# A change to a kernel

A Trainium2 kernel in Tile. Each change is traced through the code before it is run; then its result is given, and at the end why.

## The inputs

From the reference program:

~~~python
D_MODEL = 1024
BATCH = 1
SEQ = 256
DEPTH = 2
N_EVEN = (DEPTH + 1) // 2
N_ODD = DEPTH // 2
ALPHA = (2.0 * DEPTH) ** 0.25
BETA = (8.0 * DEPTH) ** -0.25
LN_EPS = 1e-5
POOL_WINDOWS = (2, 4, 8, 16)
POOL_GROUPS = len(POOL_WINDOWS)
POOL_CH = D_MODEL // 8
POOL_WIDTH = POOL_GROUPS * POOL_CH
HEAD_DIM = 64
N_Q_HEADS = D_MODEL // 128
N_KV_HEADS = 2
Q_GROUP = N_Q_HEADS // N_KV_HEADS
ATTN_WIDTH = N_Q_HEADS * HEAD_DIM
KV_WIDTH = N_KV_HEADS * HEAD_DIM
WINDOW = 128
BLOCK = 128
EVEN_IN = POOL_WIDTH + ATTN_WIDTH + 2 * KV_WIDTH
EVEN_MIX = POOL_WIDTH + ATTN_WIDTH
CHUNK = 128
SG_WIDTH = D_MODEL
SG_GROUPS = 8
SG_CH = SG_WIDTH // SG_GROUPS
D_FF = ((8 * D_MODEL // 3 + 127) // 128) * 128
N_EXPERTS = 8
TOP_K = 2
D_FF_EXPERT = 7 * D_MODEL // 2
kernel_name = "hybrid_pool_swa_gmlp_moe_deepnorm_adaln"
_first_inputs = setup_inputs
_narrow_inputs = setup_inputs
~~~

The reference program's inputs, by name, type and shape:

~~~text
x: float32 [1, 256, 1024]
c: float32 [1, 1024]
ada_w: float32 [2, 1024, 6144]
ada_b: float32 [2, 6144]
ln_g: float32 [2, 2, 1024]
ln_b: float32 [2, 2, 1024]
ev_w_in: float32 [1, 1024, 1280]
ev_pool_w: float32 [1, 4, 128, 128]
ev_pool_scale: float32 [1, 512]
ev_sink: float32 [1, 8]
ev_w_out: float32 [1, 1024, 1024]
od_w_in: float32 [1, 1024, 2048]
od_sg_ln_g: float32 [1, 1024]
od_sg_ln_b: float32 [1, 1024]
od_w_s: float32 [1, 8, 128, 128]
od_b_s: float32 [1, 8, 128]
od_w_out: float32 [1, 1024, 1024]
ffn_w_gate: float32 [1, 1024, 2816]
ffn_w_up: float32 [1, 1024, 2816]
ffn_w_down: float32 [1, 2816, 1024]
moe_w_router: float32 [1, 1024, 8]
moe_w_gate: float32 [1, 8, 1024, 3584]
moe_w_up: float32 [1, 8, 1024, 3584]
moe_w_down: float32 [1, 8, 3584, 1024]
~~~

## The kernel

This version passes the check below. Parts that the changes do not touch are left out, as marked.

~~~python
import math
import concourse.bass as bass
from concourse import masks, mybir
F32 = mybir.dt.float32
F32R = mybir.dt.float32r
I32 = mybir.dt.int32
AF = mybir.ActivationFunctionType
ALU = mybir.AluOpType
AX = mybir.AxisListType
P = 128
D = 1024
KD = D // P
S = 256
NT = S // P
ALPHA = (2.0 * 2) ** 0.25
EPS = 1e-5
DFF = 2816
NFB = DFF // P
FE = 3584
NFE = FE // 512
NE = 8
WINDOWS = (2, 4, 8, 16)
BIG = 1e33
def trunk(tc, x, c, ada_w, ada_b, ln_g, ln_b, ev_w_in, ev_pool_w, ev_pool_scale, ev_sink, ev_w_out,
          od_w_in, od_sg_ln_g, od_sg_ln_b, od_w_s, od_b_s, od_w_out, ffn_w_gate, ffn_w_up, ffn_w_down,
          moe_w_router, moe_w_gate, moe_w_up, moe_w_down, out):
    nc = tc.nc
    V, A, G, T = nc.vector, nc.scalar, nc.gpsimd, nc.tensor
    PSUM = bass.MemoryType.PSUM
    from contextlib import ExitStack
    es = ExitStack()
    ENG = mybir.EngineType
    es.enter_context(tc.manual_schedule(engines={ENG.SP}))
    in_order = es.enter_context(ExitStack())
    in_order.enter_context(tc.manual_schedule(engines={ENG.DVE, ENG.PE, ENG.Activation, ENG.Pool}))
    pool = lambda name, bufs, **kw: es.enter_context(tc.tile_pool(name=name, bufs=bufs, **kw))
    NW = 30
    ROOM = 5
    wp = pool("wp", NW)
    cst = pool("cst", 1)
    t4 = pool("t4", 2)
    sml = pool("sml", 2)
    w_in0 = ev_w_in[0]
    w_out0 = ev_w_out[0]
    def cols(w, c0, n, k0=0, nk=KD):
        return w[k0 * P:(k0 + nk) * P, c0:c0 + n].rearrange("(k p) n -> p k n", p=P)
    def rows(w, r0, nr=2):
        return w[r0:r0 + nr * P, :].rearrange("(k p) n -> p k n", p=P)
    def wtile(dt, name):
        return wp.tile([P, 1024], dt, tag="w", name=name)
    class Stream:
        AHEAD = 8
        AGE = 3
        def __init__(self):
            self.halves = []
            self.units = []
            self.made = 0
            self.ready = 0
            self.parts = {}
            self.raw = {}
            self.loaded = 0
            self.live = 0
            self.eager = False
            self.beats = 0
            self.todo = []
            self.gets = 0
            self.late = []
            self.ends = []
        def add(self, src, on_g=False, n=2):
            k = src.shape[1] // n
            self.units.append(range(len(self.halves), len(self.halves) + n))
            for i in range(n):
                self.halves.append((src[:, i * k:(i + 1) * k], on_g))
        def load(self):
            src, _ = self.halves[self.loaded]
            raw = wtile(F32, "raw").rearrange("p (k n) -> p k n", k=src.shape[1])
            nc.sync.dma_start(raw, src)
            self.raw[self.loaded] = raw
            self.loaded += 1
            self.live += 1
        def fill(self, room=ROOM):
            while self.live < NW - room and self.loaded < len(self.halves):
                self.load()
        def advance(self, n=1, lo=None):
            for _ in range(n):
                self.step(lo)
        def step(self, lo):
            if self.loaded == self.made:
                self.load()
            i = self.made
            self.made += 1
            raw = self.raw.pop(i)
            _, on_g = self.halves[i]
            if callable(on_g):
                on_g(raw)
                self.live -= 1
            else:
                self.ready += 1
                hi, lo_ = (wtile(F32R, n).rearrange("p (k n) -> p k n", k=raw.shape[1]) for n in ("hi", "lo"))
                A.activation(hi, raw, AF.Copy)
                (lo or (G if on_g else V)).tensor_tensor(lo_, raw, hi, op=ALU.subtract)
                self.parts[i] = hi, lo_
                self.live += 1
            if self.eager:
                self.fill()
        def prefetch(self):
            while self.ready < self.AHEAD and self.made < self.ends[0] and self.live < NW - 1:
                self.advance()
        def phase_end(self):
            self.ends.append(len(self.halves))
        def ensure(self, i):
            while self.made < i:
                self.advance()
            self.flush()
        def finish(self, n):
            for _ in range(n):
                self.late.pop(0)[1]()
        def flush(self, age=0):
            while self.late and self.late[0][0] + age <= self.gets:
                self.late.pop(0)[1]()
        def soon(self, n, fn):
            self.todo.append((self.beats + n, fn))
        def beat(self):
            self.beats += 1
            due = [fn for at, fn in self.todo if at <= self.beats]
            self.todo = [it for it in self.todo if it[0] > self.beats]
            for fn in due:
                fn()
        def get(self):
            unit = self.units[self.gets]
            self.gets += 1
            self.flush(self.AGE)
            for i in unit:
                while i not in self.parts:
                    self.advance()
                hi, lo = self.parts.pop(i)
                self.ready -= 1
                self.prefetch()
                for kk in range(hi.shape[1]):
                    yield hi[:, kk, :], lo[:, kk, :]
                self.live -= 2
                if self.eager:
                    self.fill()
                self.beat()
    st = Stream()
    mod = {}
    ada_end = {}
    def add_ada(l, j, spread=0, start=False, on_pe=()):
        part, c0 = divmod(j, 2)
        acc = {}
        def colsum(w, v):
            ps, i = acc["ps"], acc["n"]
            acc["n"] += 1
            for b in range(4):
                T.matmul(ps[:, i * 4 + b:i * 4 + b + 1], lhsT=w[:, b * P:(b + 1) * P], rhs=v, start=True, stop=True)
        def begin():
            if start:
                acc["ps"], acc["n"] = psum_a[0](), 0
            if len(st.late) > 2:
                st.late.pop(0)[1]()
            a = acc["a"] = accp[0].tile([P, 512], F32, tag="acc", name="acc", bufs=3)
            if part in (2, 5):
                for b in range(4):
                    r = l * 48 + j * 4 + b
                    G.tensor_scalar(a[:, b * P:(b + 1) * P], adab_rows, ident[:, r:r + 1], None, op0=ALU.mult)
        def work(h, raw):
# ... lines 167 to 169 left out
            for kk in range(2):
                k = h * 2 + kk
                w, v = raw[:, kk, :], cond[:, k:k + 1]
                if k in on_pe:
                    colsum(w, v)
                elif k >= KD - spread:
                    A.activation(w, w, AF.Copy, scale=v)
                    G.tensor_tensor(a, w, a, op=ALU.add)
                elif k == 0 and part not in (2, 5):
                    V.tensor_scalar(a, w, v, None, op0=ALU.mult)
                else:
                    V.scalar_tensor_tensor(a, w, v, a, op0=ALU.mult, op1=ALU.add)
            if h == 3:
                st.late.append((st.gets, finish))
        def finish():
            if part in (2, 5):
                ps = psum_a[0]()
                if c0 == 0:
                    mod[l, part] = t4.tile([P, D], F32, tag="gt", name="gt")
                T.matmul(ps, lhsT=ones, rhs=acc["a"], start=True, stop=True)
                A.activation(mod[l, part][:, c0 * 512:(c0 + 1) * 512], ps, AF.Copy, bias=1.0)
                return
            if c0 == 0:
                mod[l, part] = cst.tile([P, KD], F32, name=f"mod{l}{part}")
            if start:
                colsum(acc["a"], ones[:, 0:1])
                ps = sml.tile([P, 4], F32, tag="cols", name="cols")
                V.tensor_reduce(ps, acc["ps"][:, 0:4 * acc["n"]].rearrange("p (i b) -> p b i", b=4), op=ALU.add, axis=AX.X)
            else:
                ps = psum_a[0]()
                tr = accp[0].tile([P, 512], F32, tag="acct", name="acct", bufs=1)
                V.transpose(tr, acc["a"])
                quad = sml.tile([P, 4, 4], F32, tag="quad", name="quad")
                V.tensor_reduce(quad, tr.rearrange("p (m q b) -> p m q b", q=4, b=32), op=ALU.add, axis=AX.X)
                for q in range(4):
                    T.matmul(ps[q * 32:q * 32 + 32, 0:4], lhsT=fold32, rhs=quad[:, :, q], start=True, stop=True)
            bc = adab[:, l * 48 + j * 4:l * 48 + j * 4 + 4]
            V.scalar_tensor_tensor(mod[l, part][:, c0 * 4:c0 * 4 + 4], ps[:, 0:4], float(part in (1, 4)), bc,
                                   op0=ALU.add, op1=ALU.add)
        v = ada_w[l].rearrange("(p k) n -> p k n", k=KD)
        for h in range(4):
            st.halves.append((v[:, h * 2:h * 2 + 2, j * 512:(j + 1) * 512], lambda raw, h=h: work(h, raw)))
        ada_end[l, j] = len(st.halves)
    for q in range(2):
        add_ada(0, q, start=True, on_pe=() if q else (2, 5))
        add_ada(0, 2 + q, start=True, on_pe=() if q else (2, 5))
        w = [cols(w_in0, 1024, 256, q * 4, 4), cols(w_in0, 512, 512, q * 4, 4)]
        for i in (1, 0) if q == 0 else (0, 1):
            st.add(w[i], n=i + 1)
        st.add(cols(w_in0, 0, 512, q * 4, 4))
    st.add(rows(w_out0, 0))
    for j in (4, 5, 6, 7):
        add_ada(0, j, spread=4)
    for j in range(1, 4):
        st.add(rows(w_out0, j * 256))
    for j in (8, 9):
        add_ada(0, j, spread=2)
    st.phase_end()
    ADA = (0, 1, 1, 1, 2, 1, 1, 2, 1, 1, 1)
    rest = [(0, 10), (0, 11)] + [(1, j) for j in range(12)]
    for g in range(NFB // 2 + 1):
        if g < NFB // 2:
            st.add(cols(ffn_w_gate[0], g * 256, 256))
            st.add(cols(ffn_w_up[0], g * 256, 256))
            for _ in range(ADA[g]):
                add_ada(*rest.pop(0))
        if g:
            st.add(rows(ffn_w_down[0], g * 256 - 256), True)
    st.phase_end()
    for nh in range(2):
        for k0 in (0, 4):
            st.add(cols(od_w_in[0], D + nh * 512, 512, k0, 4))
    for j in range(4):
        st.add(cols(od_w_in[0], j * 256, 256))
        if rest:
            add_ada(*rest.pop(0))
    for j in range(4):
        st.add(rows(od_w_out[0], j * 256))
    assert not rest
    st.phase_end()
    def gu_units(e, f):
        for w in (moe_w_gate, moe_w_up):
            for k0 in (0, 4):
                st.add(cols(w[0, e], f * 512, 512, k0, 4))
    def d_units(e, f):
        for j in range(2):
            st.add(rows(moe_w_down[0, e], f * 512 + j * 256))
    steps = [(e, f) for e in range(NE) for f in range(NFE)]
    for i, (e, f) in enumerate(steps):
# ... lines 259 to 264 left out
    def mm3(ps, l, r, start, stop):
        T.matmul(ps, lhsT=l[0], rhs=r[0], start=start, stop=False)
        T.matmul(ps, lhsT=l[0], rhs=r[1], start=False, stop=False)
        last_mm[0] = T.matmul(ps, lhsT=l[1], rhs=r[0], start=False, stop=stop).ins
    ct = cst.tile([P, KD], F32, name="ct")
    A.dma_start(ct, c.rearrange("o (p k) -> p (o k)", k=KD))
    adab_rows = cst.tile([P, P], F32, name="adab_rows")
    V.memset(adab_rows, 0.0)
    A.dma_start(adab_rows[0:96, :], ada_b.rearrange("l (j p) -> (l j) p", p=P))
    cond = cst.tile([P, KD], F32, name="cond")
    A.activation(cond, ct, AF.Silu)
    ident = cst.tile([P, P], F32, name="ident")
    masks.make_identity(nc, ident)
    ones = cst.tile([P, P], F32, name="ones")
    V.memset(ones, 1.0)
    fold32 = cst.tile([P, 32], F32, name="fold32")
    V.tensor_reduce(fold32, ident.rearrange("p (q a) -> p a q", q=4), op=ALU.add, axis=AX.X)
    mhalf = cst.tile([P, 1], F32, name="mhalf")
    V.memset(mhalf, -0.5)
    NR = 32 + 32 + 4
    colt = cst.tile([P, NR], F32, name="colt")
    adab = cst.tile([P, 96], F32, name="adab")
    lncol = lambda i, l, j: colt[:, i * 32 + (l * 2 + j) * 8: i * 32 + (l * 2 + j) * 8 + 8]
    def bcast_row(row_ap, tag):
        bt = t4.tile([P, D], F32, tag=tag, name=tag, bufs=1)
        G.dma_start(bt, row_ap.to_broadcast([P, D]))
        return bt
    psum_a = [None]
    accp = [None]
    def fold(ml, part, l, j, name):
        st.ensure(ada_end[ml, part * 2 + 3])
        sh, sc = mod[ml, part], mod[ml, part + 1]
        sa = cst.tile([P, KD], F32, name=name + "sa")
        sb = cst.tile([P, KD], F32, name=name + "sb")
        G.tensor_tensor(sa, lncol(0, l, j), sc, op=ALU.mult)
        G.tensor_tensor(sb, lncol(1, l, j), sc, op=ALU.mult)
        G.tensor_tensor(sb, sb, sh, op=ALU.add)
        return sa, sb
    def layer_norm_stats(src, nch=2):
        s6 = sml.tile([P, nch, 6], F32, tag="s6", name="s6")
        for i in range(nch):
            V.bn_stats(s6[:, i, :], src[:, i * 512:(i + 1) * 512])
        mv = sml.tile([P, 2], F32, tag="mv", name="mv")
        V.bn_aggr(mv, s6)
        return rstd_of(mv)
    last_pow = [None]
    def rstd_of(mv):
        ve = sml.tile([P, 1], F32, tag="ve", name="ve")
        V.tensor_scalar(ve, mv[:, 1:2], EPS, None, op0=ALU.add)
        rs = sml.tile([P, 1], F32, tag="rs", name="rs")
        last_pow[0] = G.tensor_tensor(rs, ve, mhalf, op=ALU.pow).ins
        return mv[:, 0:1], rs
    def at_once(stages):
        for _ in stages:
            pass
    xt = [t4.tile([P, D], F32, tag="x", name=f"x{t}") for t in range(NT)]
    with ExitStack() as ph:
        ppool = lambda name, bufs, **kw: ph.enter_context(tc.tile_pool(name=name, bufs=bufs, **kw))
        t8 = ppool("t8", 4)
        accp[0] = ppool("accp", 1)
        hp = ppool("hp", 2)
        psy = ppool("psy", 4, space=PSUM)
        psa = ppool("psa", 4, space=PSUM)
        def hi_lo(dst_hi, dst_lo, src):
            a = A.activation(dst_hi, src, AF.Copy).ins
            return a, V.tensor_tensor(dst_lo, src, dst_hi, op=ALU.subtract).ins
        def sl2(pair, f):
            return tuple(f(p_) for p_ in pair)
        consts = t4.tile([P, 4, S], F32, tag="lng", name="consts", bufs=1)
        attn = t4.tile([P, 4, S], F32, tag="gt", name="attn")
# ... lines 335 to 337 left out
        for t in range(NT):
            n0, d0 = negd[t], dist[t]
            G.iota(n0, pattern=[[1, S]], base=-t * P, channel_multiplier=-1, allow_small_or_imprecise_dtypes=True)
            G.tensor_scalar(d0, n0, -1.0, None, op0=ALU.mult)
            V.tensor_tensor(d0, d0, n0, op=ALU.max)
            G.tensor_scalar(n0, d0, 128.0, -BIG, op0=ALU.is_gt, op1=ALU.mult)
            G.tensor_tensor(n0, n0, d0, op=ALU.subtract)
        bank = lambda: psa.tile([P, 512], F32, tag="a", name="bank")
        bank_y = lambda: psy.tile([P, 512], F32, tag="y", name="bank_y")
        sums = bank_y()
        ada_banks = (sums[:, i * 16:i * 16 + 16] for i in range(4))
        psum_a[0] = lambda: next(ada_banks)
        hh = t8.tile([P, KD, S], F32R, tag="t8", name="hh")
        hl = t8.tile([P, KD, S], F32R, tag="t8", name="hl")
        h = (hh, hl)
        def load_x(q):
            for t in range(NT):
                nc.sync.dma_start(xt[t][:, q * 512:q * 512 + 512], x[0, t * P:(t + 1) * P, q * 512:q * 512 + 512])
        def x_T(t, q):
            tp = bank().rearrange("p (k n) -> p k n", k=4)
            for k in range(4):
                T.transpose(tp[:, k, :], xt[t][:, (q * 4 + k) * P:(q * 4 + k + 1) * P], ident)
            return tp
        def modulate_x(src, q):
            hf = [hp.tile([P, 4, P], F32, tag="hf", name="hf") for _ in range(NT)]
            for k in range(4):
                kk = q * 4 + k
                sh, sc = mod[0, 0][:, kk:kk + 1], mod[0, 1][:, kk:kk + 1]
                A.activation(hf[0][:, k, :], src[0][:, k, :], AF.Identity, scale=sc, bias=sh)
                V.tensor_scalar(hf[1][:, k, :], src[1][:, k, :], sc, sh, op0=ALU.mult, op1=ALU.add)
            for t in range(NT):
                hi_lo(hh[:, q * 4:q * 4 + 4, t * P:(t + 1) * P], hl[:, q * 4:q * 4 + 4, t * P:(t + 1) * P], hf[t])
        psq = [bank_y().rearrange("p (j s) -> p j s", j=2) for i in range(2)]
        pskv = bank_y().rearrange("p (t n) -> p t n", t=2)
        psp = [bank() for t in range(NT)]
        def warm(n):
            for _ in range(n):
                T.matmul(sums[:, P:2 * P], lhsT=ones, rhs=ident, start=True, stop=True)
        def q_half(q):
            for k, w in enumerate(st.get()):
                kk = q * 4 + k
                for j in range(4):
                    mm3(psq[j // 2][:, j % 2, :], sl2(w, lambda a: a[:, j * P:(j + 1) * P]), sl2(h, lambda a: a[:, kk, :]),
                        kk == 0 and j % 2 == 0, kk == KD - 1 and j % 2 == 1)
        def kv_half(q):
            for k, w in enumerate(st.get()):
                kk = q * 4 + k
                for t in range(NT):
                    mm3(pskv[:, t, :], sl2(h, lambda a: a[:, kk, t * P:(t + 1) * P]), w, kk == 0 and t == 0, kk == KD - 1 and t == NT - 1)
        def pool_half(q):
            for k, w in enumerate(st.get()):
                kk = q * 4 + k
                for t in range(NT):
                    mm3(psp[t], sl2(h, lambda a: a[:, kk, t * P:(t + 1) * P]), w, kk == 0, kk == KD - 1)
                if k == 1:
                    yield
        sc = [None] * NT
        sms = [None] * NT
        def scores(t, banks):
            s_t = t8.tile([P, 2048], F32, tag="t8", name="scores").rearrange("p (h s) -> p h s", h=8)
            for j0 in (0, 2):
                ps = [banks[j0 // 2]().rearrange("p (j s) -> p j s", j=2) for b in range(2)]
                for j in range(2):
                    for b in range(2):
                        T.matmul(ps[b][:, j, :], lhsT=qT[j0 + j][b * 64:b * 64 + 64, t * P:(t + 1) * P],
                                 rhs=kT[b * 64:b * 64 + 64, j0 // 2, :], start=True, stop=True)
                for j in range(2):
                    for b in range(2):
                        hd = 2 * (j0 + j) + b
                        V.scalar_tensor_tensor(s_t[:, hd, :], negd[t], 2.0 ** -(hd + 1), ps[b][:, j, :],
                                               op0=ALU.mult, op1=ALU.add)
            sc[t] = s_t
        def softmax_max(t):
            m = sml.tile([P, 8], F32, tag="m", name="m")
            V.tensor_reduce(m, sc[t], op=ALU.max, axis=AX.X)
            V.tensor_tensor(m, m, sink, op=ALU.max)
            nm = sml.tile([P, 8], F32, tag="nm", name="nm")
            V.tensor_scalar(nm, m, -1.0, None, op0=ALU.mult)
            es_ = sml.tile([P, 8], F32, tag="es", name="es_")
            V.tensor_tensor(es_, sink, m, op=ALU.subtract)
            sms[t] = nm, es_
        def softmax_exp(t):
            nm, es_ = sms[t]
            sm = sml.tile([P, 8], F32, tag="sm", name="sm")
            A.activation(es_, es_, AF.Exp)
            for hd in range(8):
                A.activation(sc[t][:, hd, :], sc[t][:, hd, :], AF.Exp, bias=nm[:, hd:hd + 1],
                             accum_out=sm[:, hd:hd + 1])
            sms[t] = sm, es_
        def attend(t, copy):
            po = psa.tile([P, 8, 64], F32, tag="a", name="po")
            prT = [None] * 4
            def turned(j):
                tp = psa.tile([P, 2, 2, P], F32, tag="a", name="tpp")
                for b in range(2):
                    for s2 in range(2):
                        T.transpose(tp[:, b, s2, :], sc[t][:, 2 * j + b, s2 * P:(s2 + 1) * P], ident)
                prT[j] = t4.tile([P, 2, 2, P], F32, tag=("lng", "lnb")[j % 2], name="prT", bufs=1)
                copy(prT[j], tp)
            turned(0)
            for j in range(4):
                if j < 3:
                    turned(j + 1)
                for b in range(2):
                    for s2 in range(2):
                        T.matmul(po[:, 2 * j + b, :], lhsT=prT[j][:, b, s2, :], rhs=vt[:, s2, j // 2 * 64:j // 2 * 64 + 64],
                                 start=s2 == 0, stop=s2 == 1)
            sm, es_ = sms[t]
            V.tensor_tensor(sm, sm, es_, op=ALU.add)
            V.reciprocal(sm, sm)
            o = hp.tile([P, 8, 64], F32, tag="hf", name="o")
            V.tensor_tensor(o, po, sm.unsqueeze(2).to_broadcast([P, 8, 64]), op=ALU.mult)
            return o
        def attended(t, o):
            tp = psa.tile([P, 4, P], F32, tag="a", name="tpo")
            o = o.rearrange("p (k h) d -> p k (h d)", k=4)
            for k in range(4):
                T.transpose(tp[:, k, :], o[:, k, :], ident)
            sl = slice(4, 8), slice(t * P, (t + 1) * P)
            A.activation(yh[:, sl[0], sl[1]], tp, AF.Copy)
            V.tensor_tensor(yl[:, sl[0], sl[1]], tp, yh[:, sl[0], sl[1]], op=ALU.subtract)
        def out_proj(src):
            y = [[psy.tile([P, 512], F32, tag="y", name="y") for _ in range(2)] for _ in range(NT)]
            yield y
            def add(ks, ts=range(NT)):
                for t in ts:
                    for n in range(2):
                        for kk, w in ks:
                            mm3(y[t][n], sl2(src, lambda a: a[:, kk, t * P:(t + 1) * P]),
                                sl2(w, lambda a: a[:, n * 512:(n + 1) * 512]), kk == 0, kk == KD - 1)
            for u in range(2):
                for k, w in enumerate(st.get()):
                    add([(u * 2 + k, w)])
                    yield
            ws = list(zip(range(4, 8), list(st.get()) + list(st.get())))
            for t in range(NT):
                add(ws, (t,))
                if t == 0:
                    yield
        st.AHEAD, st.AGE = 0, 99
        tp = bank()
        T.transpose(tp[:, 0:96], adab_rows[0:96, :], ident[0:96, 0:96])
        V.tensor_copy(adab, tp[:, 0:96])
        st.advance(4)
        load_x(0)
        st.advance(1)
        st.flush()
        xT = [x_T(t, 0) for t in range(NT)]
        st.advance(3)
        st.advance(2, G)
        st.flush()
        modulate_x(xT, 0)
        st.advance(1, V)
        warm(4)
        q_half(0)
        st.advance(1, V)
        st.advance(1, G)
        kv_half(0)
        pool = pool_half(0)
        next(pool)
        rows_t = t4.tile([NR, P], F32, tag="lnb", name="rows_t", bufs=1)
        G.dma_start(rows_t[0:32, :], ln_g.rearrange("l j (k p) -> (l j k) p", p=P))
        G.dma_start(rows_t[32:64, :], ln_b.rearrange("l j (k p) -> (l j k) p", p=P))
        G.dma_start(rows_t[64:68, :], ev_pool_scale[0].rearrange("(k p) -> k p", p=P))
        sink = cst.tile([P, 8], F32, name="sink")
        G.dma_start(sink, ev_sink[0:1, :].to_broadcast([P, 8]))
        held = hp.tile([P, 8, P], F32, tag="r", name="held", bufs=1)
        wpool = held[:, 0:4, :]
        vt = held[:, 4:6, :]
        G.dma_start(wpool, ev_pool_w[0].rearrange("g c d -> c g d"))
        bs = cst.tile([8, P], F32, name="bs")
        G.dma_start(bs, od_b_s[0])
        wr = cst.tile([P, KD, NE], F32, name="wr")
        G.dma_start(wr, moe_w_router[0].rearrange("(k p) e -> p k e", p=P))
        band = [wtile(F32, "band").rearrange("p (g t n) -> p g t n", g=2, t=2) for _ in range(2)]
        for g, w in enumerate(WINDOWS):
            r = w // 2
# ... lines 515 to 519 left out
            for t in range(NT):
                G.tensor_scalar(band[g // 2][:, g % 2, t, :], dist[t], float(r), None, op0=ALU.is_le)
                G.tensor_tensor(band[g // 2][:, g % 2, t, :], band[g // 2][:, g % 2, t, :], cn, op=ALU.mult)
                G.tensor_tensor(band[g // 2][:, g % 2, t, t * P:(t + 1) * P], band[g // 2][:, g % 2, t, t * P:(t + 1) * P], ident,
                                op=ALU.subtract)
        next(pool, 0)
        st.advance(2)
        load_x(1)
        st.advance(2)
        st.eager = True
        xT = [x_T(t, 1) for t in range(NT)]
        st.advance(4)
        st.advance(1)
        st.flush()
        modulate_x(xT, 1)
        warm(12)
        st.advance(2)
        kv_half(1)
        kf = hp.tile([P, NT, 2, 2, 64], F32, tag="hf", name="kf")
        for t in range(NT):
            V.tensor_copy(kf[:, t], pskv[:, t, 0:P].rearrange("p (b d) -> p b d", b=2).unsqueeze(2).to_broadcast([P, 2, 2, 64]))
            A.activation(vt[:, t, :], pskv[:, t, P:2 * P], AF.Copy)
        q_half(1)
        st.advance(2)
        ps = bank()
        for t in range(NT):
            for b in range(2):
                T.transpose(ps[:, b * S + t * P:b * S + (t + 1) * P], kf[:, t, b].rearrange("p j d -> p (j d)"), ident)
        qall = t4.tile([P, 4, S], F32, tag="z", name="qall")
        qT = [qall[:, j, :] for j in range(4)]
        for i in range(2):
            A.activation(qall[:, 2 * i:2 * i + 2, :], psq[i], AF.Copy, scale=0.125)
        V.tensor_copy(kT, ps.rearrange("p (b s) -> p b s", b=2))
        ps = bank()
        T.transpose(ps[:, 0:NR], rows_t, ident[0:NR, 0:NR])
        V.tensor_copy(colt, ps[:, 0:NR])
        pool = pool_half(1)
        next(pool)
        st.advance(6)
        scores(0, (bank, bank_y))
        next(pool, 0)
        pt = t4.tile([P, NT, 512], F32, tag="z", name="pt")
        for t in range(NT):
            A.activation(pt[:, t, :], psp[t], AF.Copy)
        softmax_max(0)
        softmax_exp(0)
        scores(1, (bank_y, bank_y))
        psum_a[0] = bank
        softmax_max(1)
        st.advance(2)
        yh = t8.tile([P, KD, S], F32R, tag="t8", name="yh")
        yl = t8.tile([P, KD, S], F32R, tag="t8", name="yl")
        psg = []
        def pooled(g):
            ps = psa.tile([P, 512], F32, tag="a", name="psg")
            for t in range(NT):
                T.matmul(ps[:, 0:S], lhsT=pt[:, t, g * P:(g + 1) * P], rhs=band[g // 2][:, g % 2, t, :],
                         start=t == 0, stop=t == NT - 1)
            pd = hp.tile([P, S], F32, tag="hf", name="pd")
            A.activation(pd, ps[:, 0:S], AF.Copy)
            psg.append((ps, pd))
        def mixed(g):
            ps, pd = psg[g]
            T.matmul(ps[:, S:2 * S], lhsT=wpool[:, g, :], rhs=pd, start=True, stop=True)
            scale = colt[:, 64 + g:65 + g]
            A.activation(yh[:, g, :], ps[:, S:2 * S], AF.Copy, scale=scale)
            V.scalar_tensor_tensor(yl[:, g, :], ps[:, S:2 * S], scale, yh[:, g, :], op0=ALU.mult, op1=ALU.subtract)
        pooled(0)
        for g in range(4):
            if g < 3:
                pooled(g + 1)
            mixed(g)
        st.advance(2)
        softmax_exp(1)
        proj = out_proj((yh, yl))
        y = next(proj)
        o = [attend(0, V.tensor_copy)]
        st.advance(4)
        next(proj)
        attended(0, o[0])
        st.finish(2)
        next(proj)
        st.advance(2)
        o.append(attend(1, A.copy))
        st.advance(4)
        next(proj)
        attended(1, o[1])
        next(proj)
        st.advance(4)
        next(proj)
        st.finish(2)
        st.advance(8)
        at_once(proj)
        earlier = cst.tile([P, NE, NE], F32, name="earlier")
        G.iota(earlier, pattern=[[1, NE], [-1, NE]], base=0, channel_multiplier=0, allow_small_or_imprecise_dtypes=True)
        G.tensor_scalar(earlier, earlier, 0.0, None, op0=ALU.is_gt)
        upto = cst.tile([P, P], F32, name="upto")
        G.iota(upto, pattern=[[1, P]], base=0, channel_multiplier=-1, allow_small_or_imprecise_dtypes=True)
        G.tensor_scalar(upto, upto, 0.0, None, op0=ALU.is_ge)
        slot = cst.tile([P, P], F32, name="slot")
        G.iota(slot, pattern=[[1, P]], base=0, channel_multiplier=0, allow_small_or_imprecise_dtypes=True)
        def keep_warm(n):
            ps = psa.tile([P, 512], F32, tag="a", name="idle")
            for _ in range(n):
                T.matmul(ps[:, 0:P], lhsT=ones, rhs=ident, start=True, stop=True)
        def norm_modulate(y, gt, sa, sb, keep=None):
            if keep is None:
                hh, hl = (t8.tile([P, KD, S], F32R, tag="t8", name=n) for n in ("hh", "hl"))
            z = [t4.tile([P, D], F32, tag="z", name="z", bufs=2) for _ in range(NT)]
            def stats(t):
                s6 = sml.tile([P, 2, 6], F32, tag="s6", name="s6")
                for h in range(2):
                    sl = slice(h * 512, h * 512 + 512)
                    V.tensor_tensor(z[t][:, sl], y[t][h], gt[:, sl], op=ALU.mult)
                    V.scalar_tensor_tensor(z[t][:, sl], xt[t][:, sl], ALPHA, z[t][:, sl], op0=ALU.mult, op1=ALU.add)
                    V.bn_stats(s6[:, h, :], z[t][:, sl])
                mv = sml.tile([P, 2], F32, tag="mv", name="mv")
                V.bn_aggr(mv, s6)
                return rstd_of(mv)
            def transposed(t, q):
                tp = psa.tile([P, 4, P], F32, tag="a", name="tp")
                for k in range(4):
                    T.transpose(tp[:, k, :], z[t][:, (q * 4 + k) * P:(q * 4 + k + 1) * P], ident)
                return tp
            def affine(tp, t, q, eng):
                sl = slice(q * 4, q * 4 + 4), slice(t * P, (t + 1) * P)
                hf = keep[:, sl[0], sl[1]] if keep is not None else hp.tile([P, 4, P], F32, tag="hf", name="hf")
                for k in range(4):
                    kk = q * 4 + k
                    if eng is V:
                        V.tensor_scalar(hf[:, k, :], tp[:, k, :], sa[:, kk:kk + 1], sb[:, kk:kk + 1],
                                        op0=ALU.mult, op1=ALU.add)
                    else:
                        A.activation(hf[:, k, :], tp[:, k, :], AF.Identity, scale=sa[:, kk:kk + 1], bias=sb[:, kk:kk + 1])
                if keep is None:
                    A.activation(hh[:, sl[0], sl[1]], hf, AF.Copy)
                    return lambda: V.tensor_tensor(hl[:, sl[0], sl[1]], hf, hh[:, sl[0], sl[1]], op=ALU.subtract)
                return lambda: None
            mu, rs = stats(0)
            nb = sml.tile([P, 1], F32, tag="nb", name="nb")
            G.tensor_scalar(nb, mu, -1.0, rs, op0=ALU.mult, op1=ALU.mult)
            for h in range(2):
                sl = slice(h * 512, h * 512 + 512)
                A.activation(z[0][:, sl], z[0][:, sl], AF.Identity, scale=rs, bias=nb)
            tps = [transposed(0, q) for q in range(2)]
            lows = [affine(tp, 0, q, A) for q, tp in enumerate(tps)]
            mu, rs = stats(1)
            for h in range(2):
                sl = slice(h * 512, h * 512 + 512)
                V.tensor_scalar(z[1][:, sl], z[1][:, sl], mu, rs, op0=ALU.subtract, op1=ALU.mult)
            for fn in lows:
                fn()
            if keep is None:
                st.ends.pop(0)
                st.advance(1, G)
            keep_warm(12)
            tps = [transposed(1, q) for q in range(2)]
            lows = [affine(tp, 1, q, (A, V)[q]) for q, tp in enumerate(tps)]
            for fn in lows:
                fn()
            if keep is None:
                st.prefetch()
                keep_warm(4)
                return z, (hh, hl)
            return z, None
        def next_x(z, l, j):
            gr = bcast_row(ln_g[l, j:j + 1, :], "lng")
            br = bcast_row(ln_b[l, j:j + 1, :], "lnb")
            for t in range(NT):
                xt[t] = t4.tile([P, D], F32, tag="x", name="x")
                G.tensor_tensor(xt[t], z[t], gr, op=ALU.mult)
                G.tensor_tensor(xt[t], xt[t], br, op=ALU.add)
        del st.AHEAD, st.AGE
        sa, sb = fold(0, 3, 0, 0, "f0")
        z, h = norm_modulate(y, mod[0, 2], sa, sb)
        next_x(z, 0, 0)
        y = [[psy.tile([P, 512], F32, tag="y", name="y") for _ in range(2)] for _ in range(NT)]
        acts = [t8.tile([P, 2, 2, S], F32R, tag="t8", name="acts") for _ in range(2)]
        NG = NFB // 2
        def ffn_gu(g):
            pss = [psa.tile([P, 2, S], F32, tag="a", name="psgu") for _ in range(2)]
            sg = [hp.tile([P, S], F32, tag="hf", name="sg") for _ in range(2)]
            for i in range(2):
                for k, w in enumerate(st.get()):
                    for b in range(2):
# ... lines 705 to 712 left out
        def ffn_down(g):
            act = [(acts[g % 2][:, b, 0, :], acts[g % 2][:, b, 1, :]) for b in range(2)]
            if g < NG - 1:
                for b, w in enumerate(st.get()):
                    for t in range(NT):
                        for n in range(2):
                            mm3(y[t][n], sl2(act[b], lambda a: a[:, t * P:(t + 1) * P]),
                                sl2(w, lambda a: a[:, n * 512:(n + 1) * 512]), g == 0 and b == 0, False)
                return
            ws = list(st.get())
# ... lines 723 to 735 left out
        sgg = bcast_row(od_sg_ln_g[0:1, :], "lng")
        sgb = bcast_row(od_sg_ln_b[0:1, :], "lnb")
        wst = hp.tile([P, 8, P], F32, tag="r", name="wst", bufs=1)
        G.dma_start(wst, od_w_s[0].rearrange("g t s -> t g s"))
        wsT = wst
        vn = [t4.tile([P, D], F32, tag="z", name="vn") for _ in range(NT)]
        s6s = [sml.tile([P, 2, 6], F32, tag="s6", name="s6") for _ in range(NT)]
        for n in range(2):
            ps2 = [psa.tile([P, 512], F32, tag="a", name="psv") for _ in range(NT)]
# ... lines 745 to 752 left out
        for q in range(2):
            tp = psa.tile([P, 4, P], F32, tag="a", name="tpw")
# ... lines 755 to 757 left out
        for t in range(NT):
            mv = sml.tile([P, 2], F32, tag="mv", name="mv")
            V.bn_aggr(mv, s6s[t])
            mu, rs = rstd_of(mv)
            V.tensor_scalar(vn[t], vn[t], mu, rs, op0=ALU.subtract, op1=ALU.mult)
            V.tensor_tensor(vn[t], vn[t], sgg, op=ALU.mult)
            G.tensor_tensor(vn[t], vn[t], sgb, op=ALU.add)
        uT = t8.tile([P, KD, S], F32, tag="t8", name="uT")
        for u in range(4):
            ps = [psa.tile([P, 512], F32, tag="a", name="psu") for _ in range(2)]
# ... lines 768 to 773 left out
        ph_ = t8.tile([P, KD, S], F32R, tag="t8", name="ph_")
        pl_ = t8.tile([P, KD, S], F32R, tag="t8", name="pl_")
        for g in range(8):
            ps = psa.tile([P, NT, P], F32, tag="a", name="pssv")
            T.matmul(ps, lhsT=ident[0:8, g:g + 1].to_broadcast([8, P]), rhs=bs.unsqueeze(1).to_broadcast([8, NT, P]),
                     start=True, stop=False)
            for t in range(NT):
                T.matmul(ps[:, t, :], lhsT=vn[t][:, g * P:(g + 1) * P], rhs=wsT[:, g, :], start=False, stop=t == NT - 1)
            pf = hp.tile([P, S], F32, tag="hf", name="pf")
            V.tensor_tensor(pf, uT[:, g, :], ps.rearrange("p t n -> p (t n)"), op=ALU.mult)
            hi_lo(ph_[:, g, :], pl_[:, g, :], pf)
        proj = out_proj((ph_, pl_))
        y = next(proj)
        at_once(proj)
        sa, sb = fold(1, 3, 1, 0, "f1")
        hT = t8.tile([P, KD, S], F32, tag="t8", name="hT")
        z, _ = norm_modulate(y, mod[1, 2], sa, sb, hT)
        next_x(z, 1, 0)
        for t in range(NT):
            A.activation(xt[t], xt[t], AF.Copy, scale=ALPHA)
        st.flush()
        gt = mod[1, 5]
        lng = bcast_row(ln_g[1, 1:2, :], "lng")
        lnb = bcast_row(ln_b[1, 1:2, :], "lnb")
        ps = psa.tile([P, 512], F32, tag="a", name="pslg")
        for t in range(NT):
# ... lines 800 to 802 left out
        lg = cst.tile([P, NT, NE], F32, name="lg")
        V.tensor_copy(lg, ps[:, 0:NT * NE].rearrange("p (t e) -> p t e", t=NT))
        mask = cst.tile([P, NT, NE], F32, name="mask")
        gate = cst.tile([P, NT, NE], F32, name="gate")
        rank = cst.tile([P, NT, NE], F32, name="rank")
        for t in range(NT):
            oth = lg[:, t:t + 1, :].to_broadcast([P, NE, NE])
            own = lg[:, t, :].unsqueeze(2).to_broadcast([P, NE, NE])
            gtr = sml.tile([P, NE, NE], F32, tag="gtr", name="gtr")
            eq = sml.tile([P, NE, NE], F32, tag="eq", name="eq")
# ... lines 813 to 817 left out
        V.tensor_scalar(mask, rank, 2.0, None, op0=ALU.is_lt)
        ps = psa.tile([P, 512], F32, tag="a", name="pspos")
        T.matmul(ps[:, 0:NE], lhsT=upto, rhs=mask[:, 0, :], start=True, stop=True)
        T.matmul(ps[:, NE:2 * NE], lhsT=ones, rhs=mask[:, 0, :], start=True, stop=False)
        T.matmul(ps[:, NE:2 * NE], lhsT=upto, rhs=mask[:, 1, :], start=False, stop=True)
        T.matmul(ps[:, 2 * NE:3 * NE], lhsT=ones, rhs=mask[:, 0, :], start=True, stop=False)
        T.matmul(ps[:, 2 * NE:3 * NE], lhsT=ones, rhs=mask[:, 1, :], start=False, stop=True)
        posm = cst.tile([P, NT, NE], F32, name="posm")
        V.tensor_tensor(posm, mask, ps[:, 0:NT * NE].rearrange("p (t e) -> p t e", t=NT), op=ALU.mult)
        V.tensor_scalar(posm, posm, -1.0, None, op0=ALU.add)
        cmax = cst.tile([1, 1], F32, name="cmax")
        V.tensor_reduce(cmax, ps[0:1, 2 * NE:3 * NE], op=ALU.max, axis=AX.X)
        cint = cst.tile([1, 1], I32, name="cint")
        V.tensor_copy(cint, cmax)
    with ExitStack() as ph:
        ppool = lambda name, bufs, **kw: ph.enter_context(tc.tile_pool(name=name, bufs=bufs, **kw))
        m4 = ppool("m4", 1)
        m2 = ppool("m2", 2)
        m1 = ppool("m1", 1)
        psa = ppool("psa2", 4, space=PSUM)
        psy = ppool("psy2", 2, space=PSUM)
        pst = ppool("pst2", 2, space=PSUM)
        yacc = xt
        selected = [None]
        def select(e, base):
            oh = m1.tile([P, NT, P], F32, tag="oh", name="oh", bufs=2)
            for t in range(NT):
                selected[0] = V.tensor_scalar(oh[:, t, :], slot, float(base), posm[:, t, e:e + 1],
                                              op0=ALU.add, op1=ALU.is_equal).ins
            return oh
        def gather(oh, q):
            ps = pst.tile([P, 4, P], F32, tag="t", name="psg")
            for k in range(4):
                kk = q * 4 + k
                for t in range(NT):
                    T.matmul(ps[:, k, :], lhsT=z[t][:, kk * P:(kk + 1) * P], rhs=oh[:, t, :],
                             start=t == 0, stop=t == NT - 1)
            return ps
        def affine(dst, ps, q):
            for k in range(4):
                kk = q * 4 + k
                A.activation(dst[:, k, :], ps[:, k, :], AF.Identity, scale=sa[:, kk:kk + 1], bias=sb[:, kk:kk + 1])
        def expert_in(e, res):
            oh = select(e, 0)
            hh = m4.tile([P, KD, P], F32R, tag="hh", name="hh", bufs=2)
            hl = m4.tile([P, KD, P], F32R, tag="hl", name="hl", bufs=2)
            ohT = m1.tile([P, S], F32R, tag="ohT", name="ohT", bufs=2)
            res[:] = (hh, hl), ohT
            for q in range(2):
# ... lines 867 to 870 left out
                hf = m2.tile([P, 4, P], F32, tag="hf", name="hf")
                affine(hf, ps, q)
                yield
                A.activation(hh[:, sl, :], hf, AF.Copy)
                V.tensor_tensor(hl[:, sl, :], hf, hh[:, sl, :], op=ALU.subtract)
            yield
            ps = pst.tile([P, 512], F32, tag="t", name="pso")
            for t in range(NT):
                T.transpose(ps[:, t * P:(t + 1) * P], oh[:, t, :], ident)
            yield
            A.activation(ohT, ps[:, 0:S], AF.Copy)
        def by_halves(stages):
            if next(stages, stages) is not stages:
                st.soon(1, lambda: by_halves(stages))
        def up_gate(which, h, ps):
            for u in range(2):
                for k, w in enumerate(st.get()):
                    kk = u * 4 + k
                    mm3(ps, sl2(h, lambda a: a[:, kk, :]), w, kk == 0, kk == KD - 1)
        def act_T(act, res):
            ps = pst.tile([P, 4, P], F32, tag="t", name="psT")
            for k in range(4):
                T.transpose(ps[:, k, :], act[:, k * P:(k + 1) * P], ident)
            ah = m2.tile([P, 4, P], F32R, tag="ah", name="ah")
            al = m2.tile([P, 4, P], F32R, tag="al", name="al")
            res[:] = ah, al
            yield
            A.activation(ah, ps, AF.Copy)
            V.tensor_tensor(al, ps, ah, op=ALU.subtract)
        def down(f, aT, y):
            for u in range(2):
                for k, w in enumerate(st.get()):
                    kk = u * 2 + k
                    for n in range(2):
                        mm3(y[n], sl2(aT, lambda a: a[:, kk, :]), sl2(w, lambda a: a[:, n * 512:(n + 1) * 512]),
                            f == 0 and kk == 0, f == NFE - 1 and kk == 3)
        def expert_out(y, res):
            yh = m4.tile([P, D], F32R, tag="yh", name="yh")
            yl = m4.tile([P, D], F32R, tag="yl", name="yl")
            res[:] = yh, yl
            for n in range(2):
                sl = slice(n * 512, n * 512 + 512)
                yf = m1.tile([P, 512], F32, tag="yf", name="yf")
                V.tensor_tensor(yf, y[n], gt[:, sl], op=ALU.mult)
                A.activation(yh[:, sl], yf, AF.Copy)
                yield
                V.tensor_tensor(yl[:, sl], yf, yh[:, sl], op=ALU.subtract)
        def scatter(e, ohT, ys):
            for t in range(NT):
                for n in range(2):
                    sl = slice(n * 512, n * 512 + 512)
                    ps = pst.tile([P, 512], F32, tag="t", name="pssc")
                    for i, yy in enumerate(ys):
                        T.matmul(ps, lhsT=ohT[:, t * P:(t + 1) * P], rhs=yy[:, sl], start=i == 0,
                                 stop=i == len(ys) - 1)
                    yield
                    V.scalar_tensor_tensor(yacc[t][:, sl], ps, gate[:, t, e:e + 1], yacc[t][:, sl],
                                           op0=ALU.mult, op1=ALU.add)
        def load_raw(src, k):
            raw = []
            for half in range(2):
                w = wtile(F32, "raw").rearrange("p (k n) -> p k n", k=k // 2)
                nc.sync.dma_start(w, src[:, half * k // 2:(half + 1) * k // 2])
                raw += [w[:, i, :] for i in range(k // 2)]
            return raw
        def overflow(e):
            oh = select(e, P)
            h2 = m4.tile([P, KD, P], F32, tag="hh", name="h2", bufs=2)
            for q in range(2):
                affine(h2[:, q * 4:q * 4 + 4, :], gather(oh, q), q)
            y = [psy.tile([P, 512], F32, tag="y", name="y2") for _ in range(2)]
            for f in range(NFE):
                gu = []
                for w in (moe_w_gate, moe_w_up):
                    ps = psa.tile([P, 512], F32, tag="a", name="ps2")
# ... lines 946 to 950 left out
                act = m2.tile([P, 512], F32, tag="ah", name="act2")
                A.activation(act, gu[0], AF.Silu)
                V.tensor_tensor(act, act, gu[1], op=ALU.mult)
                ps = pst.tile([P, 4, P], F32, tag="t", name="psT2")
                for k in range(4):
                    T.transpose(ps[:, k, :], act[:, k * P:(k + 1) * P], ident)
                aT = m2.tile([P, 4, P], F32, tag="al", name="aT2")
# ... lines 958 to 965 left out
            yf = m4.tile([P, D], F32, tag="hl", name="yf2", bufs=2)
# ... lines 967 to 969 left out
            ps = pst.tile([P, 512], F32, tag="t", name="pso2")
            for t in range(NT):
                T.transpose(ps[:, t * P:(t + 1) * P], oh[:, t, :], ident)
            ohT = m1.tile([P, S], F32, tag="oh", name="ohT2", bufs=2)
# ... lines 974 to 979 left out
        mx = sml.tile([P, NT], F32, tag="mx", name="mx")
        V.tensor_reduce(mx, lg, op=ALU.max, axis=AX.X)
        V.tensor_tensor(gate, lg, mx.unsqueeze(2).to_broadcast([P, NT, NE]), op=ALU.subtract)
        A.activation(gate, gate, AF.Exp)
        V.tensor_tensor(gate, gate, mask, op=ALU.mult)
        sm = sml.tile([P, NT], F32, tag="sme", name="sme")
        V.tensor_reduce(sm, gate, op=ALU.add, axis=AX.X)
        V.reciprocal(sm, sm)
        V.tensor_tensor(gate, gate, sm.unsqueeze(2).to_broadcast([P, NT, NE]), op=ALU.mult)
        cnt = nc.values_load(cint[:, :], min_val=0, max_val=S)
        prev = None
        for e, f in steps:
# ... lines 992 to 997 left out
            pg = psa.tile([P, 512], F32, tag="a", name="pg")
            pu = psa.tile([P, 512], F32, tag="a", name="pu")
            up_gate(0, h, pg)
            act = m2.tile([P, 512], F32, tag="act", name="act")
# ... lines 1002 to 1006 left out
            if prev is not None:
                pe, pf, paT, pohT = prev
                if pf == 0:
                    y = [psy.tile([P, 512], F32, tag="y", name="y") for _ in range(2)]
# ... lines 1011 to 1026 left out
        for t in range(NT):
            mu, rs = layer_norm_stats(yacc[t])
            o = m4.tile([P, D], F32, tag="hh", name="o", bufs=2)
# ... lines 1030 to 1033 left out
_INS = ["x", "c", "ada_w", "ada_b", "ln_g", "ln_b", "ev_w_in", "ev_pool_w", "ev_pool_scale", "ev_sink", "ev_w_out",
        "od_w_in", "od_sg_ln_g", "od_sg_ln_b", "od_w_s", "od_b_s", "od_w_out", "ffn_w_gate", "ffn_w_up", "ffn_w_down",
        "moe_w_router", "moe_w_gate", "moe_w_up", "moe_w_down"]
def kernel(**inputs):
# ... lines 1038 to 1043 left out
    for name in _INS:
        a = np.ascontiguousarray(inputs[name])
        arrays[f"in_{name}"] = a
        args.append(nc.dram_tensor(f"in_{name}", a.shape, mybir.dt.from_np(a.dtype), kind="ExternalInput").ap())
    args.append(nc.dram_tensor("out", (1, S, D), F32, kind="ExternalOutput").ap())
# ... lines 1049 to 1053 left out
~~~

## The check

Each version is built for the chip and then run in the instruction-level simulator with its race detector on. The run must end, and the outputs must be finite and agree with the reference within bounds. A version can fail by a data race, a semaphore race, a deadlock, NaN or inf, wrong values, a read of memory that it has not written, or a refusal by the build. The simulator fills memory that was never written with NaN and refuses most reads of bytes that still belong to an earlier tile. Tile gives a tile its slot at its first write; tiles of one tag take their slots in the order in which the code first writes them, while other ready work may be reordered; a deadlock over slots is found when the kernel is built.

## Change 1, to the kernel above

~~~diff
--- before.py
+++ after.py
@@ -35,7 +35,6 @@
     in_order.enter_context(tc.manual_schedule(engines={ENG.DVE, ENG.PE, ENG.Activation, ENG.Pool}))
     pool = lambda name, bufs, **kw: es.enter_context(tc.tile_pool(name=name, bufs=bufs, **kw))
     NW = 30
-    ROOM = 5
     wp = pool("wp", NW)
     cst = pool("cst", 1)
     t4 = pool("t4", 2)
@@ -50,6 +49,7 @@
         return wp.tile([P, 1024], dt, tag="w", name=name)
     class Stream:
         AHEAD = 8
+        ROOM = 5
         AGE = 3
         def __init__(self):
             self.halves = []
@@ -78,8 +78,8 @@
             self.raw[self.loaded] = raw
             self.loaded += 1
             self.live += 1
-        def fill(self, room=ROOM):
-            while self.live < NW - room and self.loaded < len(self.halves):
+        def fill(self):
+            while self.live < NW - self.ROOM and self.loaded < len(self.halves):
                 self.load()
         def advance(self, n=1, lo=None):
             for _ in range(n):
@@ -218,12 +218,15 @@
             st.add(w[i], n=i + 1)
         st.add(cols(w_in0, 0, 512, q * 4, 4))
     st.add(rows(w_out0, 0))
-    for j in (4, 5, 6, 7):
+    for j in (4, 5):
         add_ada(0, j, spread=4)
-    for j in range(1, 4):
+    st.add(rows(w_out0, 256))
+    for j in (6, 7):
+        add_ada(0, j, spread=4)
+    for j in (2, 3):
         st.add(rows(w_out0, j * 256))
     for j in (8, 9):
-        add_ada(0, j, spread=2)
+        add_ada(0, j, spread=4)
     st.phase_end()
     ADA = (0, 1, 1, 1, 2, 1, 1, 2, 1, 1, 1)
     rest = [(0, 10), (0, 11)] + [(1, j) for j in range(12)]
@@ -474,7 +477,7 @@
                 add(ws, (t,))
                 if t == 0:
                     yield
-        st.AHEAD, st.AGE = 0, 99
+        st.AHEAD, st.AGE, st.ROOM = 0, 99, 9
         tp = bank()
         T.transpose(tp[:, 0:96], adab_rows[0:96, :], ident[0:96, 0:96])
         V.tensor_copy(adab, tp[:, 0:96])
@@ -555,41 +558,34 @@
         V.tensor_copy(colt, ps[:, 0:NR])
         pool = pool_half(1)
         next(pool)
-        st.advance(6)
+        st.advance(2)
+        st.advance(4)
         scores(0, (bank, bank_y))
         next(pool, 0)
         pt = t4.tile([P, NT, 512], F32, tag="z", name="pt")
         for t in range(NT):
             A.activation(pt[:, t, :], psp[t], AF.Copy)
         softmax_max(0)
+        psum_a[0] = bank
+        yh = t8.tile([P, KD, S], F32R, tag="t8", name="yh")
+        yl = t8.tile([P, KD, S], F32R, tag="t8", name="yl")
+        pd = t4.tile([P, 4, S], F32, tag="lnb", name="pd", bufs=1)
+        psg = []
+        for g in range(4):
+            psg.append(bank())
+            for t in range(NT):
+                T.matmul(psg[g][:, 0:S], lhsT=pt[:, t, g * P:(g + 1) * P], rhs=band[g // 2][:, g % 2, t, :],
+                         start=t == 0, stop=t == NT - 1)
+            A.activation(pd[:, g, :], psg[g][:, 0:S], AF.Copy)
         softmax_exp(0)
         scores(1, (bank_y, bank_y))
-        psum_a[0] = bank
         softmax_max(1)
-        st.advance(2)
-        yh = t8.tile([P, KD, S], F32R, tag="t8", name="yh")
-        yl = t8.tile([P, KD, S], F32R, tag="t8", name="yl")
-        psg = []
-        def pooled(g):
-            ps = psa.tile([P, 512], F32, tag="a", name="psg")
-            for t in range(NT):
-                T.matmul(ps[:, 0:S], lhsT=pt[:, t, g * P:(g + 1) * P], rhs=band[g // 2][:, g % 2, t, :],
-                         start=t == 0, stop=t == NT - 1)
-            pd = hp.tile([P, S], F32, tag="hf", name="pd")
-            A.activation(pd, ps[:, 0:S], AF.Copy)
-            psg.append((ps, pd))
-        def mixed(g):
-            ps, pd = psg[g]
-            T.matmul(ps[:, S:2 * S], lhsT=wpool[:, g, :], rhs=pd, start=True, stop=True)
+        for g in range(4):
+            ps = psg[g][:, S:2 * S]
+            T.matmul(ps, lhsT=wpool[:, g, :], rhs=pd[:, g, :], start=True, stop=True)
             scale = colt[:, 64 + g:65 + g]
-            A.activation(yh[:, g, :], ps[:, S:2 * S], AF.Copy, scale=scale)
-            V.scalar_tensor_tensor(yl[:, g, :], ps[:, S:2 * S], scale, yh[:, g, :], op0=ALU.mult, op1=ALU.subtract)
-        pooled(0)
-        for g in range(4):
-            if g < 3:
-                pooled(g + 1)
-            mixed(g)
-        st.advance(2)
+            A.activation(yh[:, g, :], ps, AF.Copy, scale=scale)
+            V.scalar_tensor_tensor(yl[:, g, :], ps, scale, yh[:, g, :], op0=ALU.mult, op1=ALU.subtract)
         softmax_exp(1)
         proj = out_proj((yh, yl))
         y = next(proj)
@@ -597,15 +593,17 @@
         st.advance(4)
         next(proj)
         attended(0, o[0])
+        st.advance(2)
+        next(proj)
         st.finish(2)
-        next(proj)
         st.advance(2)
         o.append(attend(1, A.copy))
         st.advance(4)
         next(proj)
         attended(1, o[1])
+        st.advance(2)
         next(proj)
-        st.advance(4)
+        st.advance(2)
         next(proj)
         st.finish(2)
         st.advance(8)
@@ -689,7 +687,7 @@
                 xt[t] = t4.tile([P, D], F32, tag="x", name="x")
                 G.tensor_tensor(xt[t], z[t], gr, op=ALU.mult)
                 G.tensor_tensor(xt[t], xt[t], br, op=ALU.add)
-        del st.AHEAD, st.AGE
+        del st.AHEAD, st.AGE, st.ROOM
         sa, sb = fold(0, 3, 0, 0, "f0")
         z, h = norm_modulate(y, mod[0, 2], sa, sb)
         next_x(z, 0, 0)
~~~

### Trace

**1. Diff, in order.**
- `ROOM = 5` moves into class `Stream`; `fill` reads `self.ROOM` (tag "w", 30 slots).
- Half order: w_out unit 1 moves between ada (0,5) and (0,6); (0,8) and (0,9) get `spread=4`.
- Instance `ROOM = 9` until the later `del`.
- `advance(6)` becomes 2+4. `psum_a[0] = bank` moves up.
- `pd` becomes one [P,4,S] tile, t4 tag "lnb". Four `psg` banks (tag "a") are held together. The pooled matmuls go before `softmax_exp(0)` and `scores(1)`, the mixing after.
- Two `advance(2)` are removed before `out_proj`; others are placed between the `next(proj)` calls. The first `finish(2)` follows the second `next`.
- `del` also covers `st.ROOM`.

**2. Names.** `st.ROOM = 9` sets an instance attribute and `del` exposes the class value 5. Every printed `fill` call passes no argument. No printed line still reads the outer `ROOM`. Closed on the printed lines.

**3. Halves numbered.** Ada (0,0) 0-3, (0,2) 4-7, q 8-9, kv 10, pool 11-12. Then ada (0,1) 13-16, (0,3) 17-20, kv 21, q 22-23, pool 24-25, out0 26-27. New order: ada4 28-31, ada5 32-35, out1 36-37, ada6 38-41, ada7 42-45, out2 46-47, out3 48-49, ada8 50-53, ada9 54-57. Units still come as out0..out3, so `get` hands `out_proj` rows 0, 256, 512, 768 in order.

**4. Advances by hand.** By `pool_half(1)`, 26 halves are made. 2+4 makes 26-31, so `late`=[ada4]. After attend(0), 32-35: `late`=[ada4, ada5]. `advance(2)`: 36-37. The first `finish(2)` finds exactly two. `advance(2)`: 38-39. After attend(1), `advance(4)`: 40-43, ada6 late. `advance(2)`: 44-45, ada7 late. `advance(2)`: 46-47. The fifth `next(proj)` after the `y` one pulls 48-49 through `while i not in self.parts`. The second `finish(2)` finds ada6 and ada7. `advance(8)`: 50-57. `fold` calls `ensure(58)`, already met, and `flush` finishes ada8 and ada9. Could an earlier flush empty the list? AGE is 99, so `get` never finishes any. No pop of an empty list.

**5. Ada banks.** `ada_banks` has four entries, all taken by the `start=True` pieces. Is `psum_a[0]()` called again before it becomes `bank`? ada4 is made earlier, but has `start=False`, and its finish comes after the switch. `begin` pops only above two late. Closed.

**6. Accumulators.** Tag "acc" has 3 slots. ada4 and ada5 are the only unfinished ones before the first `finish(2)`, then ada6 and ada7, then ada8 and ada9. Part of `work` is left out, but `h == 3` appends, as printed. With `spread=4`, part 4 has k=0 written by `V.tensor_scalar(a, ...)` before k=4..7 are added by `G.tensor_tensor(a, w, a)`. All those operands are SBUF, legal for GpSimd.

**7. Tag "a", 4 banks.** Do four held `psg` banks starve anything? Before them, psp takes two (released by the `pt` copies) and scores(0) takes two for j0=0 (released by the V reads). The x_T, kf and rows banks have been read. All releases precede the psg matmuls in code. Until the mixing ends, `scores(1, (bank_y, bank_y))` takes tag "y", softmax takes no bank, and no stream step or finish runs there. The next "a" tile is attend's `po`/`tpp`, after the mixed reads. No cycle.

**8. Tag "y".** scores(0) takes two and scores(1) four. sums was last read by the ada3 reduction and last written by `warm(12)`, psq was copied to qall, pskv to kf and vt. `out_proj`'s four tiles are first written after the scores are read. Closed.

**9. Accumulation bits.** The mixing matmul at columns S:2S with `start=True` clears the whole bank's bits, as the Trainium skill's PSUM page says, but not the data. The 0:S group of that bank closed at t=1 and its sum was copied to `pd[:, g, :]`. A PE write beside an ACT read of one bank would collide, but Tile serializes same-bank pairs; the matmul also reads the pd slice that copy writes.

**10. Tag "lnb", one slot.** rows_t is last read by its transpose before `colt`, ahead of pd. pd is 4·256·4 = 4096 bytes, equal to the later `bcast_row` tile: no growth. prT[1] of attend(0) takes the slot after the last `rhs=pd[:, g, :]`. All four pd slices are written before being read. Closed.

**11. Tag "t8", 4 slots.** The calls for yh and yl now precede scores(1). Does yh take the slot meant for scores(1)? Slots go by first write: hh, hl, scores0, scores1, then yh in the mixing loop. yh and yl wait for hh and hl, last read by pool_half(1). Rows 0-3 of yh are written by mixing, rows 4-7 by `attended`; projection kk 0-3 reads the former, and the `ws` adds the latter after both `attended`. attend(0)'s "lng" reuse follows the band loop's last `dist` and `cn` reads. The exact views of consts and attn are left out.

**12. Tag "w", 30 slots.** Halves 48-49 are now split inside `list(st.get())`. `live` drops by 2 per consumed half, though `ws` still needs the tiles: an undercount. With ROOM 9, fill stops at 21. Around 46-47: 23, then 21 after half 37 is retired. Consuming 46 and 47 refills to 21 counted, 25 real. Step 48: 22 counted, 26 real, 27 while its raw is held. Consumed and refilled: 27 real. Step 49: 28, transient 29. Consumed and refilled: 21+8 = 29. This is within 30. Bands were last read at the pooled matmuls. With ROOM 5 the refilling to 25 would have passed 30 while hi/lo of 48 and 49 still needed slots; the changed value closes it. The bands' earlier peak is about 23+1+2.

**13. After that.** Steps 50-57 have raws already loaded (about 21 ahead) and are ada halves that make no hi or lo: each gives up its raw and `fill` loads one in its place, so they cannot block `at_once(proj)`, which frees the eight. ROOM returns to 5 only afterwards.

**14. Engine queues.** ACT: pt, pd copies, exp(0), yh copies. DVE: max(0), scores(1), max(1), yl. PE: psg, scores(1), mixing. Each waits only on earlier code. mod[0,2], now finished one `next` later, is first read in `norm_modulate`.

**15. Weighing.** No fault was found. The riskiest places are the eight uncounted w tiles with 48-49 split inside the get, closed by `st.ROOM = 9` at a peak of 29 of 30, and the four held psg banks, closed by `scores(1, (bank_y, bank_y))`. The forecast is a pass; the remaining doubt lies in left-out lines.

Verdict before the run: it passes the check (chance of passing: 88 in 100).

### Result

The version passed the check.

## Why change 1 passed

A near version deadlocked:

~~~text
DeadlockException: Deadlock detected!
Tile lo_1110 (needed by I-1112, InstTensorTensor from kernel.py::101) is waiting for a slot of tag 'w' of pool 'wp' (bufs=30); all of that tag's slots are held by hi_1093, hi_1097, hi_1109, lo_1094, lo_1098, raw_1025, raw_1031, raw_1036, raw_1040, raw_1042, raw_1044, raw_1069, raw_1075, raw_1077, raw_1079, raw_1101, raw_1103, raw_1105, raw_1107, raw_650, raw_730, raw_732, raw_746, raw_748, raw_899, raw_903, raw_909, raw_915, raw_966, raw_970.
If the tiles on a line above must be live at the same time, raise bufs= for their tag or give some of them another tag.
  line 1047, in kernel: with tile.TileContext(nc) as tc:
~~~

From that version to this one:

~~~diff
--- before.py
+++ after.py
@@ -36,5 +36,4 @@
     pool = lambda name, bufs, **kw: es.enter_context(tc.tile_pool(name=name, bufs=bufs, **kw))
     NW = 30
-    ROOM = 5
     wp = pool("wp", NW)
     cst = pool("cst", 1)
@@ -51,4 +50,5 @@
     class Stream:
         AHEAD = 8
+        ROOM = 5
         AGE = 3
         def __init__(self):
@@ -79,6 +79,6 @@
             self.loaded += 1
             self.live += 1
-        def fill(self, room=ROOM):
-            while self.live < NW - room and self.loaded < len(self.halves):
+        def fill(self):
+            while self.live < NW - self.ROOM and self.loaded < len(self.halves):
                 self.load()
         def advance(self, n=1, lo=None):
@@ -478,5 +478,5 @@
                 if t == 0:
                     yield
-        st.AHEAD, st.AGE = 0, 99
+        st.AHEAD, st.AGE, st.ROOM = 0, 99, 9
         tp = bank()
         T.transpose(tp[:, 0:96], adab_rows[0:96, :], ident[0:96, 0:96])
@@ -688,5 +688,5 @@
                 G.tensor_tensor(xt[t], z[t], gr, op=ALU.mult)
                 G.tensor_tensor(xt[t], xt[t], br, op=ALU.add)
-        del st.AHEAD, st.AGE
+        del st.AHEAD, st.AGE, st.ROOM
         sa, sb = fold(0, 3, 0, 0, "f0")
         z, h = norm_modulate(y, mod[0, 2], sa, sb)
~~~

The tight place is `ws = list(zip(range(4, 8), list(st.get()) + list(st.get())))`. `get` runs `self.live -= 2` and `fill` for each half as soon as `list` pulls it, though `ws` still needs its hi and lo. `fill` therefore undercounts tag 'w' by two tiles per half. The line that keeps it right is `st.AHEAD, st.AGE, st.ROOM = 0, 99, 9`, read by `while self.live < NW - self.ROOM`.

The near version filled to 30-5 = 25. After the first two halves it held 4 hi/lo and 25 raws, 29 slots. The next half's hi took the 30th and its lo had none. The message prints this: hi_1093, lo_1094, hi_1097, lo_1098, hi_1109 and 25 raws, with lo_1110 waiting. The adds that would free the four sit behind that split on PE: `list` finishes before `add`, and `add(ws, (t,))` goes through kk 4..7 for each t and n, so the last reads of the four, at t=1, come in PE's fixed order after t=0's matmuls, which read the waiting lo.

With 9, fill stops at 21: 25 real after the first two halves, 27 after the third, a transient 29 in the fourth split, then 29. One slot is spare. The rule comes from the code's own accounting and the message.

On a chip. No chip run of this version is shown, and a pass in the simulator leaves that open.

The trace in hindsight. Step 12 decided it, with the right cause and the right 29 of 30. Its "23+1+2" for the bands stands as the need in real slots at the split of half 27. The counter reads 25 after that split, because the pool generator is suspended before it retires 24, but the matmuls before its `yield` have already made the last reads of 24's hi and lo. That leaves 23 real after the split, and 23+1+2 = 26 during it. The near version's 27+1+2 = 30 just fits there, and its message names a later tile.

Its words "refilling to 25 would have passed 30" reach the right conclusion but are loose about the place: refilling reaches 29, and the split of half 48 asks for slots 30 and 31, as the message shows. Step 6 leaned on left-out lines of `work`, and step 11 on unprinted views of consts and attn. The pass settles both for the simulator.

To carry over. When a generator's consumer is wrapped in `list`, recount real slots apart from the counter that the generator lowers, half by half, including the raw, hi and lo held together during a split. Do this whenever load order or split points move more splits into that call.
